# A change to a kernel

A Trainium2 kernel in raw Bass. Each change is traced through the code before it is run; then its result is given, and at the end why.

## The inputs

From the reference program:

~~~python
D_MODEL = 1024
BATCH = 1
SEQ = 256
DEPTH = 2
N_MIXERS = 2
N_MLSTM_LAYERS = (DEPTH + N_MIXERS - 1) // N_MIXERS
N_ATTN_LAYERS = DEPTH // N_MIXERS
MLSTM_HEADS = 4
MLSTM_QK_DIM = D_MODEL // (2 * MLSTM_HEADS)
MLSTM_V_DIM = D_MODEL // MLSTM_HEADS
MLSTM_CHUNK = 128
MLSTM_N_GATES = 4 * MLSTM_HEADS
MLSTM_IN_WIDTH = 2 * MLSTM_HEADS * MLSTM_QK_DIM + 2 * D_MODEL + MLSTM_N_GATES
FGATE_BIAS_LO = 3.0
FGATE_BIAS_HI = 6.0
ATTN_HEAD_DIM = 64
ATTN_Q_HEADS = D_MODEL // ATTN_HEAD_DIM
ATTN_KV_HEADS = 4
ATTN_GROUP = ATTN_Q_HEADS // ATTN_KV_HEADS
WINDOW = 128
ATTN_BLOCK = 128
ATTN_IN_WIDTH = (ATTN_Q_HEADS + 2 * ATTN_KV_HEADS) * ATTN_HEAD_DIM
ROPE_THETA = 10000.0
D_FF = -(-(8 * D_MODEL) // (3 * 256)) * 256
EPS = 1e-6
DEPTH_2 = 1
N_META = 16
BLOCK_Q = 128
RMS_EPS = 1e-6
MLA_HEADS = 16
MLA_Q_RANK = 256
MLA_KV_RANK = 128
MLA_NOPE_DIM = 64
MLA_ROPE_DIM = 32
MLA_V_DIM = 64
MLA_WIDTH = MLA_HEADS * MLA_V_DIM
FOX_HEADS = 16
FOX_HEAD_DIM = 64
def setup_inputs(seed=0):
    out = dict(first_inputs(seed))
    for name, value in second_inputs(seed + 1).items():
        if name != "x":
            out[name + "_2"] = value
    return out
def setup_inputs(seed=0):
    import zlib
    import numpy as np
    out = dict(_drawn_inputs(seed))
    spreads = {}
    factors = {'mlstm_norm_w': 3.129, 'attn_sink': 40.634, 'norm_ffn_w': 3.12}
    for name, (base, spread) in spreads.items():
        noise = np.random.default_rng([zlib.crc32(name.encode()), seed]).standard_normal(out[name].shape)
        drawn = base * np.exp(spread * noise) if base else spread * noise
        out[name] = __import__('jax').numpy.asarray(drawn.astype(out[name].dtype))
    for name, factor in factors.items():
        out[name] = (out[name] * factor).astype(out[name].dtype)
    return out
~~~

## The kernel

This version passes the check below. Parts that the changes do not touch are left out, as marked.

~~~python
from contextlib import ExitStack
import numpy as np
import concourse.bass as bass
from concourse import mybir
from concourse.alu_op_type import AluOpType as ALU
F32 = mybir.dt.float32
F32R = mybir.dt.float32r
I32 = mybir.dt.int32
ACT = mybir.ActivationFunctionType
AX = mybir.AxisListType.X
P = 128
R = 2
S = P * R
M = 16
L = M + S
D = 1024
KT = D // P
CH = 512
# ... lines 19 to 28 left out
C_AKV, C_AQ, C_AOUT = 19, 20, 22
C_C0, C_FK, C_FQ, C_FV, C_ZM, C_GA, C_BRM, C_ZF, C_GB, C_BRF, C_OUT = 35, 36, 38, 40, 42, 43, 46, 48, 49, 52, 54
# ... lines 31 to 81 left out
USE = acc_plan()
OUT_PARTS = ((0, slice(0, D)), (1, slice(0, CH)), (1, slice(CH, D)))
A_HALVES = {0: (C_AOUT, 0), 4: (C_AOUT, 1), 7: (C_AOUT + 1, 0)}
ST_TILES = {"x0": 8, "m_out": 8, "f0": 8, "x1": 8, "a_out": 8, "f1": 8, "u": 8, "cqkv": 3, "o_mla": 8, "o_fox": 8, "mixed": 8}
LAST = {("fk", 3): C_FK, ("fk", 7): C_FK + 1, ("fq", 3): C_FQ, ("fq", 7): C_FQ + 1}
for _name, _c in (("mv", C_MV), ("mout", C_MOUT), ("aout", C_AOUT), ("zm", C_ZM), ("brm", C_BRM),
                  ("ga", C_GA), ("zf", C_ZF), ("brf", C_BRF), ("gb", C_GB), ("out", C_OUT)):
    for _j in range(2):
        LAST[(_name, _j, 1)] = _c + _j * STRIDE.get(_name, 1)
for _j in range(2):
    LAST[("fv", _j, 2)] = C_FV + _j
del LAST[("brf", 1, 1)]
HALVES = {0: [(C_FK + 2, 0), (C_FK + 2, 1)]}
for _n, _keys in enumerate(RIDERS):
    if LAST.get(_keys[-1], N_CHUNKS) + 2 < N_CHUNKS and _n + 1 < 2 * NH:
        _c = LAST[_keys[-1]] + 2
        _at = _n + (len(_keys) == 2)
        HALVES.setdefault(_at, []).append((_c, 0))
        HALVES.setdefault(_at + (_c != C_FK + 3), []).append((_c, 1))
# ... lines 101 to 110 left out
def two_blocks(nc, w_main, w_side, params, rows, c_l0, c_l1, c_b2, ident_d, x_d, meta_d, pos_d, out_d):
    ctx = ExitStack()
    with ctx:
        def sb(name, shape, dt=F32):
            return ctx.enter_context(nc.sbuf_tensor(name, shape, dt))
        def sem(name):
            return ctx.enter_context(nc.semaphore(name))
        bank = [ctx.enter_context(nc.psum_tensor(f"bank{i}", [P, 512], F32)) for i in range(8)]
        acc, tp = bank[0:2], bank[2:4]
        sc_bank, as_bank = (bank[4], bank[3]), (bank[2], bank[3], bank[4], bank[6])
        def tp_bank(n):
            return bank[2] if ST["o_mla"] <= n < ST["o_fox"] + FOX_EARLY else tp[n % 2]
# ... lines 123 to 125 left out
        s_raw = sb("s_raw", [P, 2, D])
        s_hi = sb("s_hi", [P, 2, D], F32R)
        s_lo = sb("s_lo", [P, 2, D], F32R)
        h = sb("h", [P, R, D])
# ... lines 130 to 151 left out
        y_hi = s_hi[:, :, :].rearrange("p a b -> p (a b)").rearrange("p (k t) -> p k t", k=KT)
        y_lo = s_lo[:, :, :].rearrange("p a b -> p (a b)").rearrange("p (k t) -> p k t", k=KT)
# ... lines 154 to 157 left out
        XN = ar(4224, R, D)
        mqT, mkT, m_kn = ar(0, H0, S), ar(1024, H0, S), ar(2048, R, H0, DK)
        v_aug, o_gate = ar(6272, R, H0, VW), ar(8336, R, D)
# ... lines 161 to 176 left out
        cosT, sinT, a_o = ar(14720, S), ar(14976, S), ar(6272, R, D)
# ... lines 178 to 182 left out
        fkT, fqT, f_v, f_vm = ar(0, 8, L), ar(2176, 8, S), s_raw[:, :, :], ar(6272, D)
        kT, v_m, v_mm = ar(7296, NH, L), ar(11648, R, D), ar(13696, D)
        o_fox, y_mix = ar(7296, R, D), ar(9344, R, D)
# ... lines 186 to 188 left out
        meta_v = [v_mm[:, 0:CH], v_mm[:, CH:D], f_vm[:, 0:CH], f_vm[:, CH:D]]
# ... lines 190 to 193 left out
        out_sq = ar(11648, CH)
# ... lines 195 to 197 left out
        hm, um, m_tmp = ar(11904, D), ar(12928, D), ar(3328, KT, M)
        sq = ar(9840, D)
# ... lines 200 to 202 left out
        o_mla = XN
# ... lines 204 to 208 left out
        row_g = ar(6272, D)
        x_landed, w_first = [sem("x_landed0"), sem("x_landed1")], sem("w_first")
        q_hi_ok, q_lo_ok, r0_ok, r0_ps, gates_ps, mk_ps, mk_ok = (
            sem(n) for n in ("q_hi_ok", "q_lo_ok", "r0_ok", "r0_ps", "gates_ps", "mk_ps", "mk_ok"))
        w_landed = [sem("w_landed0"), sem("w_landed1")]
        w_hi_ok, w_lo_ok = sem("w_hi_ok"), sem("w_lo_ok")
        s_landed = [sem("s_landed0"), sem("s_landed1")]
        s_hi_ok, s_lo_ok, s_used = sem("s_hi_ok"), sem("s_lo_ok"), sem("s_used")
        acc_ready = [sem("acc_ready0"), sem("acc_ready1")]
        acc_free = [sem("acc_free0"), sem("acc_free1")]
        tp_ready, st_hi_ok, st_lo_ok = sem("tp_ready"), sem("st_hi_ok"), sem("st_lo_ok")
        xn_ready = sem("xn_ready")
        h_ready, h_half = sem("h_ready"), sem("h_half")
        av_ok = sem("av_ok")
        um_ok, um_ps, um_g, um_hi, um_lo, ru_ok, ru_ps, rrow_ok = (
            sem(n) for n in ("um_ok", "um_ps", "um_g", "um_hi", "um_lo", "ru_ok", "ru_ps", "rrow_ok"))
        hg_ok = sem("hg_ok")
        rs_ok, rb_ps = sem("rs_ok"), sem("rb_ps")
        ss_ok = sem("ss_ok")
        in_landed, meta_landed, c0_landed, c1_landed, c2_landed = (
            sem("in_landed"), sem("meta_landed"), sem("c0_landed"), sem("c1_landed"), sem("c2_landed"))
        pos_landed, rowg_landed = sem("pos_landed"), [sem("rowg_landed0"), sem("rowg_landed1")]
        silu_ok, g_tp, g_hi_ok, g_lo_ok = sem("silu_ok"), sem("g_tp"), sem("g_hi_ok"), sem("g_lo_ok")
        zero_ok = sem("zero_ok")
        out_landed = sem("out_landed")
# ... lines 234 to 236 left out
        gr_ok, fa_ok, fe_ok, rows_ok, hl_ok, mc_ps, mc_ok = (sem(n) for n in ("gr_ok", "fa_ok", "fe_ok", "rows_ok", "hl_ok", "mc_ps", "mc_ok"))
        kn_ps, kn_ok, bc_ps, t_ok, in_ps, ei_ok = (sem(n) for n in ("kn_ps", "kn_ok", "bc_ps", "t_ok", "in_ps", "ei_ok"))
        s0_ps, wt_ok, sd_ok, kw_ok, c_ps, c_ok, qi_ok = (sem(n) for n in ("s0_ps", "wt_ok", "sd_ok", "kw_ok", "c_ps", "c_ok", "qi_ok"))
        n_ps, rd_ok, hf_ok, n_done, hs_ok, va_ok = (sem(n) for n in ("n_ps", "rd_ok", "hf_ok", "n_done", "hs_ok", "va_ok"))
        og1_ok = sem("og1_ok")
        n_bank = (bank[6], bank[7], bank[4], bank[6])
        c_bank = (bank[5], bank[7])
        ang_ok, tab_ok, rot_ok, es_in, es_ok = (sem(n) for n in ("ang_ok", "tab_ok", "rot_ok", "es_in", "es_ok"))
        sc_ps, nm_ok, p_ok, pt_ps, pt_ok, ptm_ok, o_ps, o_ok = (
            sem(n) for n in ("sc_ps", "nm_ok", "p_ok", "pt_ps", "pt_ok", "ptm_ok", "o_ps", "o_ok"))
        k_ok, cum_ok = sem("k_ok"), sem("cum_ok")
        f_ps, f1_ok, f2_ok, ncum_ok, kpe_ps, kp_ok, kr_ps = (
            sem(n) for n in ("f_ps", "f1_ok", "f2_ok", "ncum_ok", "kpe_ps", "kp_ok", "kr_ps"))
# ... lines 250 to 256 stand in the diff
        @block.sync
        def _(sp):
            def main_half(c, g):
                dst = w_raw[:, g, :, :].rearrange("p k n -> p (k n)")
                sp.dma_start(dst, w_main[c, g]).then_inc(w_landed[g], 16)
            def main(c):
# ... lines 263 to 296 left out
            for c, units in ((C_FK, (U_K, U_V)), (C_FK + 1, (U_Q, U_Q + 1)), (C_FQ, (U_Q + 2,)), (C_FQ + 1, (U_Q + 3,))):
# ... lines 298 to 300 left out
            with sp.Fori(C_FV, N_CHUNKS) as c:
                main(c)
            out_rows = out_d.rearrange("(r p) d -> p r d", p=P)
            for i, (r, part) in enumerate(OUT_PARTS):
                sp.wait_ge(z_ok, Z_GATED + i + 1)
                sp.dma_start(out_rows[:, r, part], XN[:, r, part]).then_inc(out_landed, 16)
            sp.wait_ge(out_landed, 16 * len(OUT_PARTS))
        @block.gpsimd
        def _(pool):
# ... lines 310 to 319 left out
            for hh in range(H0):
# ... lines 321 to 335 left out
                n = USE[("mo", hh // 2, hh % 2)]
                pool.wait_ge(acc_free[n % 2], n // 2 + 1)
# ... lines 338 to 340 left out
            pool.dma_start(hm[0:M, :], meta_d).then_inc(meta_landed, 16)
            pool.dma_start(a_mask, c_l1.rearrange("p (r s) -> p r s", r=R)).then_inc(c1_landed, 16)
            pool.dma_start(pos_i[:, :], pos_d.to_broadcast([P, S])).then_inc(pos_landed, 16)
            pool.wait_ge(h_ready, 3)
            pool.dma_start(b2c, c_b2[:, 0:L + S]).then_inc(c2_landed, 16)
            pool.dma_start(b2k, c_b2[:, L + S:]).then_inc(c2_landed, 16)
# ... lines 347 to 357 stand in the diff
                pe.matmul(out, ah, bh, start=first, stop=False)
                pe.matmul(out, ah, bl, start=False, stop=False)
                return pe.matmul(out, al, bh, start=False, stop=last)
            def acc_wait(key):
                n = USE[key]
                if n >= 2:
                    pe.wait_ge(acc_free[n % 2], n // 2)
                return acc[n % 2]
            def done(ins, key):
                ins.then_inc(acc_ready[USE[key] % 2], 1)
            def tok_cols(t):
                return slice(0, P) if t == 2 else slice(M + t * P, M + (t + 1) * P)
            def part_a(c, key, t, k0, k1, sh=x_hi, sl=x_lo, n0=0, n1=CH, moved=0):
                bank_ = acc_wait(key) if k0 == 0 else acc[USE[key] % 2]
# ... lines 372 to 381 left out
            def part_meta(c, key, k0, k1):
                bank_ = acc_wait(key) if k0 == 0 else acc[USE[key] % 2]
# ... lines 384 to 391 left out
            def part_b(c, key, b, t0, k0=0, k1=KT):
                bank_ = acc_wait(key) if k0 == 0 else acc[USE[key] % 2]
# ... lines 394 to 400 left out
            def evacuated(*keys):
                for key in keys:
                    pe.wait_ge(acc_free[USE[key] % 2], USE[key] // 2 + 1)
# ... lines 404 to 432 left out
            def xn(r, k):
                return XN[:, r, k * P:(k + 1) * P]
# ... lines 435 to 440 left out
            def halves_tile(c, key, b0, k, to=None):
                bank_ = to
                if to is None:
                    bank_ = acc_wait(key) if k == 0 else acc[USE[key] % 2]
# ... lines 445 to 466 left out
            for k0 in (0, KT // 2):
                for i in range(2):
# ... lines 469 to 472 left out
                    elif i == 0:
                        pe.wait_ge(r0_ok, 1)
                        for r in range(R):
                            turned = pe.transpose(bank[4][:, r * P:(r + 1) * P], stat[:, 24 + r:25 + r].to_broadcast([P, P]), ident[:, :])
                        turned.then_inc(r0_ps, 1)
# ... lines 478 to 557 left out
            def m_out_tiles(k):
                for r in range(R):
                    part_a(C_MOUT, ("mout", 0, r), r, k, k + 1, sh=y_hi, sl=y_lo, moved=M)
# ... lines 561 to 569 left out
            mixer_rest("mout", C_MOUT, "f0", y_hi, y_lo)
            def ffn(layer, mixer, next_st):
                name, c0, u0 = f"ffn{layer}", C_FFN[layer], U_DOWN[layer]
                n0 = USE[(name, 0, 0)]
                def up(f, j, transposes):
                    slot = (c0 + j) % 2
                    for r in range(R):
                        b_ = (n0 + r) % 2
                        pe.wait_ge(acc_free[b_], (n0 + r) // 2 + f)
                        for k in range(KT):
# ... lines 580 to 584 left out
                            ins = mm3(acc[b_][:, :], x_hi[:, k, cols], x_lo[:, k, cols],
                                      w_hi[:, slot, k, :], w_lo[:, slot, k, :], k == 0, k == KT - 1)
                        ins.then_inc(acc_ready[b_], 1)
                def turn(f):
                    for r in range(R):
                        pe.wait_ge(acc_free[(n0 + r) % 2], (n0 + r) // 2 + f + 1)
# ... lines 591 to 628 left out
                def first(k, r):
# ... lines 630 to 632 left out
                    ins = mm3(acc[(n0 + r) % 2][:, :], x_hi[:, k, cols], x_lo[:, k, cols],
# ... lines 634 to 636 left out
                for r in range(R):
                    pe.wait_ge(acc_free[(n0 + r) % 2], (n0 + r) // 2)
# ... lines 639 to 662 left out
            def a_value_tiles(k):
                bank_ = acc_wait(("av",)) if k == 0 else acc[USE[("av",)] % 2]
# ... lines 665 to 716 left out
            def a_out_turn(k):
# ... lines 718 to 721 left out
                to_stationary("a_out", lambda r, k: a_o[:, r, k * P:(k + 1) * P], None, 0, ks=(k,))
            def a_out_tiles(k):
                st_wait("a_out", k)
                for r in range(R):
                    part_a(C_AOUT, ("aout", 0, r), r, k, k + 1, sh=y_hi, sl=y_lo, moved=M)
# ... lines 727 to 758 left out
            mixer_rest("aout", C_AOUT, "f1", y_hi, y_lo)
# ... lines 760 to 769 left out
            part_b(C_FK, ("fk", 0), 0, 0)
# ... lines 771 to 778 left out
            part_b(C_FK, ("fk", 1), 1, 0)
            pe.wait_ge(kp_ok, 1)
            pe.matmul(bank[6][:, 0:L], k_sum[0:64, :], kp[0:64, :], start=True, stop=True).then_inc(kr_ps, 1)
            part_b(C_FK, ("fk", 2), 2, 0)
# ... lines 783 to 786 left out
            part_b(C_FK, ("fk", 3), 3, 0, 0, KT // 2)
            cqkv_turn(2)
            part_b(C_FK, ("fk", 3), 3, 0, KT // 2, KT)
# ... lines 790 to 815 left out
            def mla_query(n):
                if n < 3:
                    b = acc_wait(("uq", n))
                else:
                    b = bank[2]
                    if n > 3:
                        pe.wait_ge(uq_ok, n - 3)
# ... lines 823 to 832 left out
                else:
                    ins.then_inc(uq_ps, 1)
# ... lines 835 to 870 left out
            def meta_turn(g):
                pe.wait_ge(mp_ok, GROUP * (g + 1))
                if g == 0:
                    pe.wait_ge(uq_ok, GROUP + 1)
                pe.wait_ge(st_lo_ok, (ST["o_mla"], ST["o_mla"] + 4, ST["o_mla"] + 8, ST["o_fox"] + FOX_EARLY)[g])
# ... lines 876 to 884 left out
            def spread(key):
                i = list(SPREADS.values()).index(key)
                pe.wait_ge(uq_ok, list(SPREADS)[i] + 1)
# ... lines 888 to 895 left out
            def rider(key, half):
                kind = key[0]
                if kind in ("fk", "fq"):
                    b = key[1]
                    c = (C_FK if kind == "fk" else C_FQ) + b // 4
                    part_b(c, key, b % 4, 0 if kind == "fk" else M)
                    return
                c = {"fv": C_FV, "zm": C_ZM, "brm": C_BRM, "ga": C_GA, "zf": C_ZF, "brf": C_BRF, "gb": C_GB,
                     "out": C_OUT}[kind] + key[1] * STRIDE.get(kind, 1)
                if kind == "fv" and key[2] == 0:
                    pe.wait_ge(xm_ok, 1)
                    part_meta(c, key, 4 * half, 4 * half + 4)
                    return
                t = key[2] - 1 if kind == "fv" else key[2]
                y = kind in ("brm", "brf")
                part_a(c, key, t, 4 * half, 4 * half + 4, sh=y_hi if y else x_hi, sl=y_lo if y else x_lo,
                       moved=M if y else 0)
            def riders(keys, half):
                if len(keys) == 2:
                    rider(keys[half], 0)
                elif keys:
                    rider(keys[0], half)
            def head_scores(n):
                if n < 3:
                    evacuated(("uq", n))
                else:
                    pe.wait_ge(uq_ok, n - 2)
# ... lines 923 to 933 left out
            def o_fox_turn(k):
                to_stationary("o_fox", lambda r, k: o_fox[:, r, k * P:(k + 1) * P], z_ok, 10, ks=(k,))
# ... lines 936 to 990 left out
            def o_fox_rows(r, k):
                return o_fox[:, r, k * P:(k + 1) * P]
            def mixed_rows(r, k):
                return y_mix[:, r, k * P:(k + 1) * P]
            y_tiles("o_fox", o_fox_rows, {FOX_EARLY: 12}, C_BRF, [("brf", 0, r) for r in range(R)], y_hi, y_lo, M, FOX_EARLY)
            for half in range(2):
                rider(("brf", 1, 0), half)
            to_stationary("mixed", mixed_rows, z_ok, 14, ks=range(2))
            for half in range(2):
# ... lines 1000 to 1005 stand in the diff
        def _(act):
            def split_main(c, slot):
                for g in range(2):
                    act.wait_ge(w_landed[g], 16 * c + 16)
                    act.activation(w_hi[:, slot, 4 * g:4 * g + 4, :], w_raw[:, g, :, :], ACT.Copy).then_inc(w_hi_ok, 1)
            def split_side(u, after=None):
                act.wait_ge(s_landed[u % 2], 16 * (u // 2 + 1))
                if after is not None:
                    act.wait_ge(acc_ready[USE[after] % 2], USE[after] // 2 + 1)
                act.activation(s_hi[:, u % 2, :], s_raw[:, u % 2, :], ACT.Copy).then_inc(s_hi_ok, 1)
            def acc_in(key):
                n = USE[key]
                act.wait_ge(acc_ready[n % 2], n // 2 + 1)
                return acc[n % 2]
            def freed(ins, key):
                ins.then_inc(acc_free[USE[key] % 2], 1)
                if key in LAST and [key] not in RIDERS and LAST[key] + 2 < N_CHUNKS:
                    split_main(LAST[key] + 2, LAST[key] % 2)
            def carry(out, key, width=CH, scale=1.0, rows=P):
                b = acc_in(key)
                freed(act.activation(out, b[0:rows, 0:width], ACT.Copy, scale=scale), key)
            def meta_in(out, rest, key, width):
                b = acc_in(key)
                act.activation(rest[0:M, 0:width], b[2 * M:3 * M, 0:width], ACT.Copy)
                act.activation(out, b[0:M, 0:width], ACT.Copy).then_inc(acc_free[USE[key] % 2], 1)
# ... lines 1031 to 1039 left out
            def sums(name, src, after, value, scratch=XN):
                act.wait_ge(after, value)
                for r in range(R):
                    ins = act.activation(scratch[:, r, :], src[:, r, :], ACT.Square, accum_out=stat[:, r:r + 1])
                ins.then_inc(ss_ok, 1)
# ... lines 1045 to 1054 left out
            def split_half(c, slot, g):
                act.wait_ge(w_landed[g], 16 * c + 16)
                act.activation(w_hi[:, slot, 4 * g:4 * g + 4, :], w_raw[:, g, :, :], ACT.Copy).then_inc(w_hi_ok, 1)
            act.wait_ge(zero_ok, 1)
            act.activation(stat[:, 30:31], stat[:, 30:31], ACT.Square)
# ... lines 1060 to 1062 left out
            for k in range(KT):
# ... lines 1064 to 1071 left out
                if k in (2, 3):
                    r = k - 2
                    ins = act.activation(XN[:, r, :], h[:, r, :], ACT.Square, accum_out=stat[:, r:r + 1])
                    if r:
                        ins.then_inc(ss_ok, 1)
            split_side(0)
            split_half(1, 1, 0)
            split_half(1, 1, 1)
# ... lines 1080 to 1083 left out
            acc_in(("mq", 1))
# ... lines 1085 to 1092 left out
            for c in range(2):
                for r in range(R):
# ... lines 1095 to 1098 left out
                    else:
                        key = ("mv", c, r)
                        act.activation(v_aug[:, r, 2 * c:2 * c + 2, 0:DV], acc_in(key)[:, :], ACT.Copy,
                                       scale=stat[:, 24 + r:25 + r]).then_inc(acc_free[USE[key] % 2], 1)
# ... lines 1103 to 1105 left out
            def squares(hh):
                act.wait_ge(n_done, 2 * hh + 2)
                for r in range(R):
                    ins = act.activation(m_sq[:, 4 * r + hh, :], XN[:, r, hh * DV:(hh + 1) * DV], ACT.Square,
                                         accum_out=stat[:, 4 * (hh // 2) + 2 * r + hh % 2:4 * (hh // 2) + 2 * r + hh % 2 + 1])
                if hh % 2:
                    ins.then_inc(ss_ok, 1)
            def gate_in_0(hh):
                key = ("mo", hh // 2, hh % 2)
                b = acc_in(key)
                freed(act.activation(o_gate[:, hh % 2, hh // 2 * CH:(hh // 2 + 1) * CH], b[:, :], ACT.Tanh,
                                     scale=half_0[:, hh % 2:hh % 2 + 1]), key)
            m2_tile = lambda k: y_hi[:, k, :]
            for hh in range(H0):
# ... lines 1120 to 1131 left out
                split_half(C_MO + 1 + hh // 2, 1 - hh // 2, hh % 2)
# ... lines 1133 to 1139 left out
                for r in range(R):
                    n = 4 * hh + 2 * r
                    act.wait_ge(rd_ok, 2 * hh + r + 1)
                    act.activation(XN[:, r, hh * DV:(hh + 1) * DV], n_bank[2 * r][:, 0:DV], ACT.Copy,
# ... lines 1144 to 1148 left out
            def mixer_out(name, c, ffn_st, gain):
                acc_in((name, 0, 1))
# ... lines 1151 to 1156 left out
                def square(r):
                    return act.activation(XN[:, r, :], h[:, r, :], ACT.Square, accum_out=stat[:, r:r + 1])
                tile(0, 1)
                acc_in((name, 1, 1))
# ... lines 1161 to 1166 left out
                square(1).then_inc(ss_ok, 1)
# ... lines 1168 to 1173 left out
                split_half(c + 3, slot, 1)
            mixer_out("mout", C_MOUT, "f0", "norm_ffn0")
            def ffn(layer, after):
                c0, u0, n0 = C_FFN[layer], U_DOWN[layer], USE[(f"ffn{layer}", 0, 0)]
                def gate(f):
                    for r in range(R):
                        act.wait_ge(acc_ready[(n0 + r) % 2], (n0 + r) // 2 + f + 1)
                        act.activation(ffn_nat[:, 0, r, :], acc[(n0 + r) % 2][:, 0:256], ACT.Silu,
                                       scale=stat[:, 24 + r:25 + r]).then_inc(silu_ok, 1)
                def turned(f, hi=ffh):
                    act.wait_ge(g_tp, FB * layer + f + 1)
                    act.activation(hi, bank[2][:, :].rearrange("p (k t) -> p k t", k=2), ACT.Copy).then_inc(g_hi_ok, 1)
                def block_(f, j, last=False, first=False):
                    if not first:
                        turned(f - 1)
# ... lines 1189 to 1191 left out
                    for s in range(2):
                        slot = (u0 + s) % 2
                        hi = s_hi[:, slot, :]
                        if last and s:
                            turned(f, last_gh)
# ... lines 1197 to 1205 left out
                turned(0)
                split_main(c0 + 2, c0 % 2)
                block_(1, 1, first=True)
                if layer == 0:
                    act.wait_ge(meta_landed, 16)
                    act.activation(um[0:M, :], hm[0:M, :], ACT.Square, accum_out=stat[0:M, 0:1]).then_inc(ss_ok, 1)
# ... lines 1212 to 1221 left out
                for g in range(2):
                    split_half(c0 + FB + 1, c0 % 2, g)
# ... lines 1224 to 1234 left out
            acc_in(("ak",))
            for g in range(2):
                split_half(C_AQ + 1, (C_AQ + 1) % 2, g)
# ... lines 1238 to 1257 left out
            for n in range(NH):
# ... lines 1259 to 1261 left out
                act.activation(a_pt[:, n % 2, :, :], bank[5][:, :].rearrange("p (a b) -> p a b", a=4), ACT.Copy).then_inc(pt_ok, 1)
                if n + NG - 1 < NH:
                    a_exps(n + NG - 1)
                if n in A_HALVES:
                    c, g = A_HALVES[n]
                    split_half(c, c % 2, g)
# ... lines 1268 to 1275 stand in the diff
            def u_():
                def square(row, col):
                    act.drain()
                    return act.activation(sq, row, ACT.Square, accum_out=stat[:, col:col + 1])
                gains = lambda k: gain_u[:, k:k + 1]
                split_st("u", x_tile(x_hi), gains, ks=range(4))
                act.wait_ge(h_ready, 4)
                square(h[:, 0, :], 0)
                split_st("u", x_tile(x_hi), gains, ks=(4,))
                square(h[:, 1, :], 1).then_inc(ss_ok, 1)
# ... lines 1286 to 1289 left out
                square(XN[:, 0, :], 2)
                split_st("u", x_tile(x_hi), gains, ks=(7,))
                square(XN[:, 1, :], 3).then_inc(ss_ok, 1)
# ... lines 1293 to 1299 left out
            for i in range(3):
                act.activation(cqn[:, i, 0:256], cn[:, i, 0:256], ACT.Square, accum_out=stat[:, i:i + 1])
                ins = act.activation(cqn[:, i, 256:384], cn[:, i, 256:384], ACT.Square, accum_out=stat[:, 3 + i:4 + i])
            ins.then_inc(ss_ok, 1)
            act.activation(stat[:, 31:32], stat[:, 31:32], ACT.Exp, scale=0.0)
            split_main(C_FK + 1, (C_FK + 1) % 2)
# ... lines 1306 to 1310 left out
            for p in range(0, 8, 2):
                if p % 4 < 2:
                    b = acc_in(("uk", p))
# ... lines 1314 to 1345 left out
            def gate_in(key):
                b = acc_in(key)
# ... lines 1348 to 1356 left out
                out = y_mix if key[0] == "ga" else XN
                freed(act.activation(out[:, key[2], key[1] * CH:(key[1] + 1) * CH], b[:, :], ACT.Tanh,
                                     scale=half_u[:, key[2]:key[2] + 1]), key)
            def turn_halves(n):
                for c, g in HALVES.get(n, ()):
                    split_half(c, c % 2, g)
            def rider(key):
                kind = key[0]
                if kind in ("fk", "fq"):
                    if key in LAST:
                        acc_in(key)
                elif kind == "fv":
                    if key[1:] == (0, 0):
                        act.wait_ge(s_lo_ok, N_UNITS)
                    cols = slice(key[1] * CH, (key[1] + 1) * CH)
                    if key[2] == 0:
                        meta_in(f_vm[0:M, cols], fv_rest, key, CH)
                    else:
                        carry(f_v[:, key[2] - 1, cols], key, scale=scale_u[:, key[2] - 1:key[2]])
                elif kind in ("brm", "brf"):
                    if key in LAST and LAST[key] + 2 < N_CHUNKS:
                        acc_in(key)
                        if [key] not in RIDERS:
                            split_main(LAST[key] + 2, LAST[key] % 2)
                elif kind == "out":
                    carry(o_fox[:, key[2], key[1] * CH:(key[1] + 1) * CH], key)
                else:
                    gate_in(key)
# ... lines 1385 to 1398 left out
            for n in range(2 * NH):
# ... lines 1400 to 1402 left out
                if len(keys) == 2:
                    rider(keys[0])
                if n == 2 * NH - 1:
                    meta_turned(GROUP_ENDS[n])
                if n in MLA_TURNS:
                    split_st("o_mla", lambda k: y_hi[:, k, :], ks=MLA_TURNS[n])
                if n in FOX_TURNS:
                    split_st("o_fox", lambda k: y_hi[:, k, :], ks=FOX_TURNS[n])
# ... lines 1411 to 1414 left out
                if keys:
                    rider(keys[-1])
                turn_halves(n)
                if n in (1, 5):
                    act.wait_ge(uq_ps, n // 4 * 4 + 1)
# ... lines 1420 to 1422 left out
            for g in range(2):
                split_half(C_BRF + 1, (C_BRF + 1) % 2, g)
            split_st("o_fox", lambda k: y_hi[:, k, :], ks=range(4, KT))
            for i, key in enumerate(TAIL_KEYS):
                if i == len(TAIL_KEYS) - 1:
                    split_st("mixed", x_tile(x_hi), lambda k: 0.5, ks=(0, 1))
                rider(key)
            acc_in(TAIL_KEYS[-1])
            split_both("mixed", lambda k: 0.5, C_OUT + 1, (C_OUT + 1) % 2, first=2)
            for c in range(2):
                for r in range(R):
# ... lines 1434 to 1442 stand in the diff
                for g in range(2):
                    dve.wait_ge(w_hi_ok, 2 * c + g + 1)
                    dve.tensor_tensor(w_lo[:, slot, 4 * g:4 * g + 4, :], w_raw[:, g, :, :],
                                      w_hi[:, slot, 4 * g:4 * g + 4, :], ALU.subtract).then_inc(w_lo_ok, 1)
            def rest_side(u):
                dve.wait_ge(s_hi_ok, u + 1)
# ... lines 1449 to 1452 left out
            def acc_in(key):
                n = USE[key]
                dve.wait_ge(acc_ready[n % 2], n // 2 + 1)
                return acc[n % 2]
            def rest_st(name, hi, lo, scale=None, a=M, ks=None):
                for k in range(ST_TILES[name]) if ks is None else ks:
                    n = ST[name] + k
                    dve.wait_ge(st_hi_ok, n + 1)
                    src = tp_bank(n)[:, a:L]
                    if scale is None:
                        ins = dve.tensor_tensor(lo(k), src, hi(k), ALU.subtract)
                    else:
                        ins = dve.scalar_tensor_tensor(out=lo(k), in0=src, scalar=scale(k), in1=hi(k),
                                                       op0=ALU.mult, op1=ALU.subtract)
                    ins.then_inc(st_lo_ok, 1)
            def rstd_steps(name, parts, rows=P, first=0, out=24):
                i, n = RMS[name], sum(w for w, _ in parts)
                dve.wait_ge(ss_ok, i + 1)
# ... lines 1471 to 1498 left out
            def rest_both(name, scale, c, slot, first=0, second=True, hi=None, lo=None):
                for k in range(first, KT):
                    rest_st(name, hi or x_tile(x_hi), lo or x_tile(x_lo), scale, ks=(k,))
# ... lines 1502 to 1508 left out
            def scaled_rows(src):
                for r in range(R):
                    ins = dve.tensor_scalar(XN[:, r, :], src[:, r, :], root_col(r), None, ALU.mult)
                return ins
            def rest_half(c, slot, g):
                dve.wait_ge(w_hi_ok, 2 * c + g + 1)
                dve.tensor_tensor(w_lo[:, slot, 4 * g:4 * g + 4, :], w_raw[:, g, :, :],
                                  w_hi[:, slot, 4 * g:4 * g + 4, :], ALU.subtract).then_inc(w_lo_ok, 1)
            dve.wait_ge(in_landed, 32)
            for k in range(KT):
                rest_st("x0", x_tile(x_hi), x_tile(x_lo), lambda k: pcol("norm_mix0", k), ks=(k,))
# ... lines 1520 to 1524 left out
            rest_half(1, 1, 0)
            rstd("x0", [(R, D)])
# ... lines 1527 to 1535 left out
            rest_half(1, 1, 1)
            for i in range(2):
                n = USE[("mq", i)]
                scaled_pair(mqT[:, 2 * i:2 * i + 2, :], acc_in(("mq", i)), DK ** -0.5, acc_free[n % 2])
# ... lines 1540 to 1580 left out
            rest_half(3, 1, 0)
            dve.drain()
            dve.tensor_scalar(rn, rm, -1.0, None, ALU.mult)
            rest_half(3, 1, 1)
# ... lines 1585 to 1605 left out
            def gated(pair):
                dve.wait_ge(og1_ok, 2 * pair + 2)
                for hh in (2 * pair, 2 * pair + 1):
                    for r in range(R):
                        xs = XN[:, r, hh * DV:(hh + 1) * DV]
# ... lines 1611 to 1614 left out
            m2_tiles = dict(hi=lambda k: y_hi[:, k, :], lo=lambda k: y_lo[:, k, :])
            def m_out_rest(ks):
                rest_st("m_out", scale=lambda k: pcol("mlstm_norm", k), ks=ks, **m2_tiles)
            dve.wait_ge(c0_landed, 16)
            dve.wait_ge(mc_ok, 1)
            for hh in range(H0):
# ... lines 1621 to 1638 left out
                if hh < H0 - 2:
                    rest_half(C_MO + 1, 1, hh)
                elif hh == H0 - 1:
                    rest_half(C_MO + 2, 0, 0)
                dve.drain()
                for r in range(R):
                    for d in range(2):
# ... lines 1646 to 1657 left out
                        else:
# ... lines 1659 to 1663 left out
                            xs = XN[:, r, hh * DV:(hh + 1) * DV]
# ... lines 1665 to 1676 left out
            def mixer_out(name, ch, ffn_st, gain):
                for c in range(2):
                    for r in range(R):
                        key = (name, c, r)
                        if (c, r) == (1, 1):
                            rest_st(ffn_st, x_tile(x_hi), x_tile(x_lo), lambda k: pcol(gain, k), ks=range(2))
                        b = acc_in(key)
                        hs = h[:, r, c * CH:(c + 1) * CH]
                        dve.tensor_tensor(hs, hs, b[:, :], ALU.add).then_inc(acc_free[USE[key] % 2], 1)
# ... lines 1686 to 1689 left out
                tile = lambda *ks: rest_st(ffn_st, x_tile(x_hi), x_tile(x_lo), lambda k: pcol(gain, k), ks=ks)
                slot, steps = (ch + 1) % 2, rstd_steps(ffn_st, [(R, D)])
# ... lines 1692 to 1732 left out
            def meta_rows():
                rstd("meta", [(1, D)], rows=M, out=28)
                dve.tensor_scalar(um[0:M, :], hm[0:M, :], stat[0:M, 28:29], None, ALU.mult).then_inc(um_ok, 1)
            def ffn(layer, first_tiles, after):
                c0, u0, n0 = C_FFN[layer], U_DOWN[layer], USE[(f"ffn{layer}", 0, 0)]
                def product(f, between=None):
                    for r in range(R):
                        if r and between is not None:
                            between()
                        b_ = (n0 + r) % 2
                        dve.wait_ge(silu_ok, 2 * FB * layer + 2 * f + r + 1)
                        dve.scalar_tensor_tensor(out=ffn_nat[:, 1, r, :], in0=acc[b_][:, 256:512], scalar=root_col(r),
                                                 in1=ffn_nat[:, 0, r, :], op0=ALU.mult, op1=ALU.mult).then_inc(acc_free[b_], 1)
                def turned(f, hi=ffh, lo=ffl):
# ... lines 1747 to 1749 left out
                def block_(f, j, last=False, first=False, between=None):
                    if not first:
                        turned(f - 1)
                    product(f, between)
                    if not last:
                        rest_main(c0 + f + 2, (c0 + j) % 2)
                    for s in range(2):
                        slot = (u0 + s) % 2
                        hi, lo = s_hi[:, slot, :], s_lo[:, slot, :]
                        if last and s:
                            turned(f, last_gh, last_gl)
# ... lines 1761 to 1767 left out
                turned(0)
                rest_main(c0 + 2, c0 % 2)
                block_(1, 1, first=True)
                block_(2, 2, between=angles if layer == 0 else None)
# ... lines 1772 to 1774 left out
                block_(FB - 2, 1, between=meta_rows if layer == 0 else None)
                block_(FB - 1, 2, last=True)
                rest_half(c0 + FB + 1, c0 % 2, 0)
# ... lines 1778 to 1790 left out
            def rotated(key, out):
                b = acc_in(key)
# ... lines 1793 to 1795 left out
                dve.tensor_tensor(a_sin, both, sin2, ALU.mult).then_inc(acc_free[USE[key] % 2], 1)
# ... lines 1797 to 1800 left out
            def x1_tiles(ks):
                rest_st("x1", x_tile(x_hi), x_tile(x_lo), lambda k: pcol("norm_mix1", k), ks=ks)
            def x1():
                x1_tiles((2, 3))
                rest_half(C_AQ, C_AQ % 2, 1)
                x1_tiles(range(4, KT))
                rstd("x1", [(R, D)])
# ... lines 1808 to 1815 left out
                n = USE[("av",)]
                dve.wait_ge(acc_free[n % 2], n // 2 + 1)
# ... lines 1818 to 1822 left out
            for g in range(2):
                rest_half(C_AQ + 1, (C_AQ + 1) % 2, g)
# ... lines 1825 to 1877 left out
            for j in range(NG):
                if j:
                    group_attended(j - 1)
                if j < NG - 1:
                    group_masked(j + 1)
                if j < 2:
                    rest_half(C_AOUT, C_AOUT % 2, j)
# ... lines 1885 to 1895 stand in the diff
                              g.rearrange("p (k t) -> p k t", t=1).to_broadcast([P, KT, M]), ALU.mult).then_inc(um_g, 1)
            dve.tensor_tensor(gain_u, g, pcol("norm_final", 0, KT), ALU.mult)
            dve.wait_ge(um_hi, 1)
            dve.tensor_tensor(x_lo[:, :, 0:M], m_tmp, x_hi[:, :, 0:M], ALU.subtract).then_inc(um_lo, 1)
            mixer_out("aout", C_AOUT, "f1", "norm_ffn1")
            def u_tiles(ks):
                rest_st("u", x_tile(x_hi), x_tile(x_lo), lambda k: gain_u[:, k:k + 1], ks=ks)
            def u_():
                u_tiles((2, 3))
                dve.wait_ge(rowg_landed[0], 16)
                for r in range(R):
# ... lines 1907 to 1915 stand in the diff
                dve.drain()
                dve.wait_ge(ss_ok, RMS["u"] + 1)
                dve.tensor_tensor(stat[:, 2:4], stat[:, 2:4], half_u, ALU.mult)
                dve.drain()
                rstd("u", [(R, D)], first=2)
# ... lines 1921 to 1926 stand in the diff
            dve.wait_ge(ru_ps, 1)
            dve.tensor_copy(r_row[:, M:L], bank[6][:, 0:S])
            dve.drain()
            def keys_scaled(b):
                bk = acc_in(("fk", b))
                dve.tensor_tensor(fkT[:, b, :], bk[:, 0:L], r_row, ALU.mult).then_inc(acc_free[USE[("fk", b)] % 2], 1)
            def queries_scaled(b):
                bk = acc_in(("fq", b))
                dve.scalar_tensor_tensor(out=fqT[:, b, :], in0=bk[:, 0:S], scalar=HD ** -0.5, in1=r_row[:, M:L],
                                         op0=ALU.mult, op1=ALU.mult).then_inc(acc_free[USE[("fq", b)] % 2], 1)
# ... lines 1937 to 1946 left out
            rest_half(C_FK + 1, (C_FK + 1) % 2, 0)
            keys_scaled(2)
            rest_st("cqkv", x_tile(cst_h, 0), x_tile(cst_l, 0), lambda k: pcol("q_norm", k), a=0)
# ... lines 1950 to 1955 left out
            for p in range(1, 8, 2):
                if p % 4 < 2:
                    b = acc_in(("uk", p))
# ... lines 1959 to 1963 left out
                ins.then_inc(acc_free[USE[("uk", p)] % 2] if p % 4 < 2 else uk_dve, 1)
            rest_side(U_Q)
            rest_half(C_FK + 1, (C_FK + 1) % 2, 1)
# ... lines 1967 to 1976 left out
            def query(n):
                if n < 3:
                    b, free = acc_in(("uq", n)), acc_free[USE[("uq", n)] % 2]
                else:
                    dve.wait_ge(uq_ps, n - 2)
                    b, free = bank[2], uq_ok
# ... lines 1983 to 1990 left out
            def gate(key):
# ... lines 1992 to 1999 left out
                if key in ZN:
                    i, z = ZN[key], acc[USE[key] % 2]
                    t = z_t[:, i % 2, :]
                    dve.wait_ge(th_ok, i + 1)
                    out = (o_mla if key[0] == "zm" else o_fox)[:, r, cols]
                    dve.scalar_tensor_tensor(out=t, in0=t, scalar=1.0, in1=z[:, :], op0=ALU.add,
                                             op1=ALU.mult).then_inc(acc_free[USE[key] % 2], 1)
# ... lines 2007 to 2011 left out
                b, y = acc_in(key), y_mix[:, r, cols]
                g = y if key[0] == "brm" else XN[:, r, cols]
                gate_key = ("ga" if key[0] == "brm" else "gb", c, r)
                dve.wait_ge(acc_free[USE[gate_key] % 2], USE[gate_key] // 2 + 1)
                ins = dve.scalar_tensor_tensor(out=g, in0=g, scalar=1.0, in1=b[:, :], op0=ALU.add, op1=ALU.mult)
                ins.then_inc(acc_free[USE[key] % 2], 1)
# ... lines 2018 to 2034 left out
            def group_out(g):
# ... lines 2036 to 2038 left out
                for r in range(R):
                    ins = dve.tensor_tensor((o_mla if g < 2 else o_fox)[:, r, cols].rearrange("p (a e) -> p a e", a=GROUP),
# ... lines 2041 to 2056 left out
            for r in range(R):
                dve.tensor_scalar(h[:, r, :], XN[:, r, :], fin_u[:, r:r + 1], None, ALU.mult)
# ... lines 2059 to 2064 left out
            for n in range(2 * NH):
# ... lines 2066 to 2080 left out
                dve.tensor_copy(pt[:, 0:384], bank[5][:, 0:384]).then_inc(pt_ok, 1)
                if n + 2 < NH or n in FOX_PAIRS:
                    head_masked(n + 2)
                if n in SPREADS:
                    spread(SPREADS[n])
                turned = ()
                if n in MLA_TURNS:
# ... lines 2088 to 2099 stand in the diff
                    take[keys[1][0]](keys[1][1])
# ... lines 2101 to 2106 stand in the diff
            group_out(2 * NH // GROUP - 1)
            for r in range(R):
                out = o_fox[:, r, CH:D]
                dve.scalar_tensor_tensor(out=out, in0=z_t[:, r, :], scalar=half_u[:, r:r + 1], in1=out, op0=ALU.mult,
                                         op1=ALU.mult).then_inc(z_ok, 1)
            rest_half(C_BRF + 1, (C_BRF + 1) % 2, 0)
            rest_st("o_fox", lambda k: y_hi[:, k, :], lambda k: y_lo[:, k, :], ks=range(4, KT))
            rest_half(C_BRF + 1, (C_BRF + 1) % 2, 1)
            for i, key in enumerate(TAIL_KEYS):
                if i == len(TAIL_KEYS) - 1:
                    rest_st("mixed", x_tile(x_hi), x_tile(x_lo), lambda k: 0.5, ks=(0, 1))
                gate(key)
                after_key(key)
            rest_both("mixed", lambda k: 0.5, C_OUT + 1, (C_OUT + 1) % 2, first=2)
            dve.wait_ge(rowg_landed[1], 16)
            def row_root():
                x, y, t = stat[:, 8:9], stat[:, 16:17], stat[:, 0:1]
                dve.tensor_scalar(x, t, 1.0 / D, EPS, ALU.mult, ALU.add)
                dve.drain()
                dve.tensor_scalar(y.bitcast(I32), x.bitcast(I32), -0.5, float(0x5F3759DF), ALU.mult, ALU.add)
                dve.tensor_scalar(x, x, -0.5, None, ALU.mult)
                for step in range(3):
                    dve.drain()
                    dve.scalar_tensor_tensor(out=t, in0=y, scalar=y, in1=x, op0=ALU.mult, op1=ALU.mult)
                    dve.drain()
                    dve.scalar_tensor_tensor(out=y if step < 2 else root_col(0), in0=t, scalar=1.5, in1=y, op0=ALU.add, op1=ALU.mult)
                dve.drain()
# ... lines 2134 to 2149 stand in the diff
                                                     in1=h[:, r, part], op0=ALU.mult, op1=ALU.add).then_inc(z_ok, 1)
def k_tiles(w):
    return w.reshape(-1, P, w.shape[1]).transpose(1, 0, 2)
def main_chunks(i):
    def cols(w, idx=None):
        w = w if idx is None else w[:, idx]
        n = w.shape[1]
        for a in range(0, n, CH):
            part = w[:, a:a + CH]
            if part.shape[1] < CH:
                part = np.concatenate([part, np.zeros((D, CH - part.shape[1]), part.dtype)], 1)
# ... lines 2161 to 2190 left out
def side_units(i):
    g = i["mlstm_w_in"][0][:, 3072:]
    gates = np.zeros((D, P), g.dtype)
    for q in range(4):
        gates[:, 32 * q:32 * q + H0] = g[:, q * H0:(q + 1) * H0]
    units = [k_tiles(gates).reshape(P, D)]
    for j in range(2):
        units += list(i["ffn_w_out"][j].reshape(2 * FB, P, D))
    kv = i["w_ukv_2"][0].reshape(P, NH, 2, HD)
    units += [kv[:, :, 0].reshape(P, D), kv[:, :, 1].reshape(P, D)]
# ... lines 2201 to 2204 left out
    for j in range(4):
        units.append(k_tiles(q[:, 4 * j:4 * j + 4].reshape(256, CH)).reshape(P, D))
# ... lines 2207 to 2245 left out
def kernel(**inputs):
# ... lines 2247 to 2250 left out
    rows = np.stack([np.broadcast_to(i["norm_final_w"], (P, D)), np.broadcast_to(i["post_norm_g_2"][0], (P, D))])
# ... lines 2252 to 2259 left out
    out = nc.dram_tensor("out_dram", (S, D), F32, kind="ExternalOutput").ap()
    two_blocks(nc, *aps, out)
    r = run_bass_kernel_spmd(nc, [arrays], core_ids=[0])
    return r.results[0]["out_dram"].reshape(1, S, D)
~~~

## The check

Each version is built for the chip and then run in the instruction-level simulator with its race detector on. The run must end, and the outputs must be finite and agree with the reference within bounds. A version can fail by a data race, a semaphore race, a deadlock, NaN or inf, wrong values, a read of memory that it has not written, or a refusal by the build. The simulator fills memory that was never written with NaN and refuses most reads of bytes that still belong to an earlier tile. The race detector takes semaphore waits and drains, with what follows from them, as order. Queue order serves between TensorE's matmuls and transposes, except in the row-tile case below; on another engine it does not order a compute instruction's write after an earlier compute instruction's read, whatever the distance. It also counts as data races, when nothing orders them, two engines on one PSUM bank and 32-partition quadrant, reads included; two matmuls from different row tiles of one tiling mode into one bank and quadrant; and two Pool instructions in which different Q7 cores both read or both write the same 16 partitions, the cores being counted from each operand's start partition. A wait on an engine's compute instruction covers its earlier compute instructions. Most reads of SBUF or PSUM bytes last written under another tensor's name are refused, padding included.

## Change 1, to the kernel above

~~~diff
--- before.py
+++ after.py
@@ -250,7 +250,7 @@
         th_ok, z_ok, meta_part, xm_ok = sem("th_ok"), sem("z_ok"), sem("meta_part"), sem("xm_ok")
         vm_ok, uk_ps, uk_act, uk_dve = sem("vm_ok"), sem("uk_ps"), sem("uk_act"), sem("uk_dve")
         mp_ok, og_ps, og_ok, rep_ok, vu_ok = sem("mp_ok"), sem("og_ps"), sem("og_ok"), sem("rep_ok"), sem("vu_ok")
-        uq_ps, uq_ok, pm_ok = sem("uq_ps"), sem("uq_ok"), sem("pm_ok")
+        uq_ps, uq_ok, sq_ok = sem("uq_ps"), sem("uq_ok"), sem("sq_ok")
         sp_ps, sp_ok, mt_ps, mt_ok = sem("sp_ps"), sem("sp_ok"), sem("mt_ps"), sem("mt_ok")
         uk_bank = {2: bank[5], 3: bank[7]}
         A1, A2, A3 = 0, NH, 2 * NH
@@ -347,11 +347,6 @@
             pool.dma_start(row_g, rows[0]).then_inc(rowg_landed[0], 16)
             pool.wait_ge(og_ok, 4)
             pool.dma_start(row_g, rows[1]).then_inc(rowg_landed[1], 16)
-            pool.wait_ge(rowg_landed[1], 16)
-            for r in range(R):
-                n = USE[("out", 1, r)]
-                pool.wait_ge(acc_free[n % 2], n // 2 + 1)
-                pool.tensor_tensor(XN[:, r, CH:D], o_fox[:, r, CH:D], row_g[:, CH:D], ALU.mult).then_inc(pm_ok, 1)
         @block.tensor
         def _(pe):
             def mm3(out, ah, al, bh, bl, first, last):
@@ -1000,6 +995,7 @@
                 rider(("brf", 1, 1), half)
             y_tiles("mixed", mixed_rows, {4: 16}, C_OUT, [("out", 0, r) for r in range(R)], x_hi, x_lo, 0, 2)
             for r in range(R):
+                pe.wait_ge(sq_ok, r + 1)
                 for half in range(2):
                     rider(("out", 1, r), half)
         @block.scalar
@@ -1268,8 +1264,7 @@
                 if n >= NH - NG:
                     i = n - (NH - NG)
                     split_st("a_out", lambda k: y_hi[:, k, :], ks=(2 * i, 2 * i + 1))
-                    if i == 1:
-                        split_half(C_AOUT + 1, (C_AOUT + 1) % 2, 1)
+            split_half(C_AOUT + 1, (C_AOUT + 1) % 2, 1)
             act.wait_ge(um_g, 1)
             act.activation(x_hi[:, :, 0:M], m_tmp, ACT.Copy).then_inc(um_hi, 1)
             mixer_out("aout", C_AOUT, "f1", "norm_ffn1")
@@ -1434,9 +1429,7 @@
                     act.drain()
                     ins = act.activation(out_sq, acc_in(("out", c, r))[:, :], ACT.Square,
                                          accum_out=stat[:, 2 + 2 * r + c:3 + 2 * r + c])
-                    if c == 1:
-                        ins.then_inc(ss_ok, 1)
-                    rider(("out", c, r))
+                    ins.then_inc(ss_ok if c else sq_ok, 1)
         @block.vector
         def _(dve):
             def rest_main(c, slot):
@@ -1885,11 +1878,10 @@
                     rotated(("aq", 2 + j), aqT[:, 2 + j, :, :])
                 elif j == 2:
                     rest_half(C_AOUT + 1, (C_AOUT + 1) % 2, 0)
-            rest_st("a_out", lambda k: y_hi[:, k, :], lambda k: y_lo[:, k, :], ks=range(4))
-            rest_half(C_AOUT + 1, (C_AOUT + 1) % 2, 1)
-            rest_st("a_out", lambda k: y_hi[:, k, :], lambda k: y_lo[:, k, :], ks=(4, 5))
+            rest_st("a_out", lambda k: y_hi[:, k, :], lambda k: y_lo[:, k, :], ks=range(6))
             group_attended(NG - 1)
             rest_st("a_out", lambda k: y_hi[:, k, :], lambda k: y_lo[:, k, :], ks=(6, 7))
+            rest_half(C_AOUT + 1, (C_AOUT + 1) % 2, 1)
             dve.wait_ge(um_ps, 1)
             g = pcol("pre_norm", 0, KT)
             dve.tensor_tensor(m_tmp, bank[6][:, 0:KT * M].rearrange("p (k t) -> p k t", k=KT),
@@ -1907,9 +1899,7 @@
                     dve.tensor_tensor(XN[:, r, :], h[:, r, :], row_g, ALU.mult).then_inc(hg_ok, 1)
                     u_tiles((4 + r,))
                 next_sides(1, (0,))
-                u_tiles((6,))
-                rest_half(C_FK, C_FK % 2, 1)
-                u_tiles((7,))
+                u_tiles((6, 7))
                 rstd("fin", [(R, D)])
                 dve.tensor_copy(fin_u, stat[:, 24:26])
                 dve.tensor_tensor(half_u, stat[:, 24:26], stat[:, 24:26], ALU.mult)
@@ -1921,6 +1911,7 @@
                 dve.tensor_tensor(scale_u, fin_u, stat[:, 24:26], ALU.mult)
                 dve.drain()
                 dve.tensor_scalar(half_u, scale_u, 0.5, None, ALU.mult).then_inc(ru_ok, 1)
+                rest_half(C_FK, C_FK % 2, 1)
                 next_sides(1, (1,))
             ffn(1, u_tiles, u_)
             dve.memset(r_row[:, 0:M], 1.0)
@@ -2088,12 +2079,11 @@
                     turned = [("o_mla", k) for k in MLA_TURNS[n]]
                 if n in FOX_TURNS:
                     turned = [("o_fox", k) for k in FOX_TURNS[n]]
-                for name, k in turned[0:1]:
+                for name, k in turned:
                     rest_st(name, lambda k: y_hi[:, k, :], lambda k: y_lo[:, k, :], ks=(k,))
                 for c, g in HALVES.get(n - 1, ()):
-                    rest_half(c, c % 2, g)
-                for name, k in turned[1:]:
-                    rest_st(name, lambda k: y_hi[:, k, :], lambda k: y_lo[:, k, :], ks=(k,))
+                    if (c, g) != (C_FV, 1):
+                        rest_half(c, c % 2, g)
                 if n and n % GROUP == 0:
                     group_out(n // GROUP - 1)
                 if len(keys) == 2:
@@ -2101,6 +2091,8 @@
                 elif keys:
                     gate(keys[-1])
                     after_key(keys[-1])
+                if (C_FV, 1) in HALVES.get(n, ()):
+                    rest_half(C_FV, C_FV % 2, 1)
                 if n in (1, 5):
                     rest_side(U_Q + 2 + n // 4)
             head_root(2 * NH - 1)
@@ -2134,16 +2126,14 @@
             for c in range(2):
                 half = slice(c * CH, (c + 1) * CH)
                 for r in range(R):
+                    key = ("out", c, r)
+                    dve.tensor_tensor(XN[:, r, half], acc_in(key)[:, :], row_g[:, half], ALU.mult).then_inc(acc_free[USE[key] % 2], 1)
                     if c == 0:
-                        n = USE[("out", c, r)]
-                        dve.wait_ge(acc_free[n % 2], n // 2 + 1)
-                        dve.tensor_tensor(XN[:, r, half], o_fox[:, r, half], row_g[:, half], ALU.mult)
                         continue
                     dve.wait_ge(ss_ok, RMS[f"post{r}"] + 1)
                     dve.tensor_tensor(stat[:, 0:1], stat[:, 2 + 2 * r:3 + 2 * r], stat[:, 3 + 2 * r:4 + 2 * r], ALU.add)
                     dve.drain()
                     row_root()
-                    dve.wait_ge(pm_ok, r + 1)
                     for rr, part in OUT_PARTS:
                         if rr == r:
                             dve.scalar_tensor_tensor(out=XN[:, r, part], in0=XN[:, r, part], scalar=root_col(0),
~~~

### Trace

**Step 1. The hunks in order.**
- H1: semaphore `pm_ok` is replaced by `sq_ok`.
- H2: Pool loses the product `XN[:, r, CH:D] = o_fox * row_g`, with its waits on `rowg_landed[1]` and `acc_free` and its increment of `pm_ok`.
- H3: PE waits `sq_ok >= r + 1` before each `("out", 1, r)` group; banks `acc[0]`, `acc[1]`.
- H4: ACT moves `split_half(C_AOUT + 1, ..., 1)` behind the head loop; `w_hi`, `w_hi_ok`.
- H5: the final ACT `Square` increments `ss_ok` (c = 1) or `sq_ok` (c = 0); `rider(("out", c, r))` goes, and with it the copy into `o_fox` and its increment of `acc_free`.
- H6: DVE moves `rest_half(C_AOUT + 1, ..., 1)` behind the `a_out` tiles 6 and 7.
- H7, H8: DVE moves `rest_half(C_FK, ..., 1)` to the end of `u_`.
- H9: all `turned` tiles precede the `rest_half` calls; `(C_FV, 1)` is skipped there.
- H10: `rest_half(C_FV, ..., 1)` runs in trip n instead of n + 1.
- H11: DVE reads `acc_in(key)` directly from PSUM, writes `XN[:, r, half]` and increments `acc_free`.
- H12: the DVE wait on `pm_ok` goes.

**Step 2. Who reads the `("out", 0, 0)` bank now (H5, H11)?**
PE writes the group in `y_tiles("mixed", ..., C_OUT, [("out", 0, r) ...])`. Its readiness is counted on `acc_ready[USE[key] % 2]`. With n = `USE[("out", 0, 0)]`, both engines have the same `acc_in`: a wait on `acc_ready[n % 2] >= n // 2 + 1`, returning `acc[n % 2]`.

ACT reads it in `act.activation(out_sq, acc_in(("out", c, r))[:, :], ACT.Square, ...)`. DVE now reads it in `dve.tensor_tensor(XN[:, r, half], acc_in(key)[:, :], row_g[:, half], ALU.mult)`. Each access covers `[128, 512]` fp32, that is the whole 2 KiB bank on all four quadrants.

Before the change DVE never touched this bank. ACT squared it, copied it to `o_fox` through `carry`, and DVE read the SBUF copy after `acc_free`.

**Step 3. Does anything order the two reads for c = 0, r = 0?**
DVE's waits in front of its read are: the `st_hi_ok` and `w_hi_ok` waits within `rest_both("mixed", ...)`, `rowg_landed[1] >= 16`, and `acc_ready`. The first two are raised by ACT's `split_both("mixed", ...)`, which comes before ACT's final loop. They cover ACT instructions earlier than the `Square`, not the `Square`. `rowg_landed[1]` comes from a Pool DMA behind `og_ok >= 4`, unrelated to the `Square`.

The `Square` increments `sq_ok`. The only wait on `sq_ok` is PE's in H3. DVE never waits on it.

In the other direction, ACT's `Square` is preceded by `act.drain()` and `acc_in`. The drain orders ACT's own instructions only. The DVE read increments `acc_free`, on which ACT's final loop has no wait.

So two engines are released by one `acc_ready` value and read one bank and quadrant with no order between them. The check counts that as a data race, reads included. The Trainium skill, "PSUM — Partial Sum Buffer", states that a ScalarE read against a VectorE read of one bank and quadrant raises `PSUM_COLLISION` and can return wrong data.

**Step 4. The other three trips.**
- (0, 1): the same pattern on this key's bank. DVE `continue`s after (0, 0) with no wait; ACT only drains. Unordered again.
- (1, 0): PE waits `sq_ok >= 1`, writes, raises `acc_ready`. Both engines read. DVE's `dve.wait_ge(ss_ok, RMS["post0"] + 1)` stands after its PSUM read, so it does not order that read against the `Square`.
- (1, 1): DVE has waited on `post0` only, which covers the `Square` of (1, 0). The `Square` of (1, 1) and the DVE read are unordered.

All four keys carry the conflict.

**Step 5. Is the PE overwrite in H3 safe?**
`acc_plan` is left out. If the four keys are consecutive, n to n + 3, then (1, r) reuses the bank of (0, r). `part_a` with `k0 == 0` calls `acc_wait`, which for n + 2 waits `acc_free[n % 2] >= n // 2 + 1`. DVE's read of (0, 0) supplies that increment. `sq_ok >= r + 1` covers ACT's read of (0, r), since ACT increments once for (0, 0) and once for (0, 1). Both readers are then ordered before the overwrite. The counts hold: one `acc_free` increment per key, now from DVE; `ss_ok` still gains two. No cycle arises, because the c = 0 reads wait on nothing that follows H3.

**Step 6. Waits lost with H2, H5 and H12; operands.**
`dve.wait_ge(rowg_landed[1], 16)` precedes the loop, so `row_g` has landed. The new instruction has one PSUM input, one SBUF input and an fp32 SBUF output, which is legal on DVE. `XN[:, r, CH:D]` is now written by DVE and later read by DVE; `dve.drain()` and the drains in `row_root()` stand between. The write over `XN` follows earlier gate traffic: DVE's `gate` waits on `acc_free` of the `gb` key, covering ACT's `Tanh` writes, and DVE's `acc_ready` wait reaches back through PE's `mixed` transposes, which wait on `z_ok`. The increments of `z_ok` lie partly in lines 2007 to 2011 and 2018 to 2034, left out. The store still waits on `z_ok`, raised by the last DVE instruction.

**Step 7. H4 and H6: a deadlock on the `C_AOUT + 1` half?**
`C_AOUT + 1` = 23, g = 1: DVE waits `w_hi_ok >= 2 * 23 + 1 + 1 = 48`. ACT issues the halves (22, 0), (22, 1), (23, 0) at n = 0, 4, 7, giving 45, 46, 47, and (23, 1) behind the loop gives 48. The order of increments is unchanged. ACT's `a_out` tiles 0 to 7 precede it, and DVE's `rest_st` of those tiles precedes its wait. PE's `a_out_tiles` use chunk 22 only in the printed lines; chunk 23 belongs to `mixer_rest`. PE's weight waits are left out. The printed lines show no cycle.

**Step 8. H7 and H8.**
`C_FK` = 36, g = 1 waits `w_hi_ok >= 74`. Only `u_tiles((7,))`, the `rstd` steps and the `ru_ok` increment move ahead of it; no other `rest_half` is printed in between, so `w_lo_ok` keeps its order. PE first uses the chunk at `part_b(C_FK, ("fk", 0), 0, 0)`. ACT's lines 1286 to 1289 and 1293 to 1299 and SP's `main` are left out, so a cycle cannot be tested there.

**Step 9. H9 and H10.**
`C_FV` = 40 = `C_FQ + 2`, so `HALVES` holds (40, 0) at `_at` and (40, 1) at `_at + 1`, as 40 differs from `C_FK + 3` = 39. DVE runs (40, 0) in trip `_at + 1` through `HALVES.get(n - 1)`, and (40, 1) later in that same trip: 81, then 82. In trip `_at + 2` it is skipped, so it runs once. ACT issues it at `turn_halves(n)` of trip `_at + 1`, after `rider(keys[-1])`; DVE waits after its own rider work. An inversion of `w_lo_ok` needs another half listed ahead of (40, 1) in that entry; `RIDERS` is left out. For `turned`, ACT's `split_st` of trip n precedes `turn_halves(n)`, and the halves of n − 1 were issued earlier, so the new DVE order waits on nothing later.

**Step 10. Forecast.**
The moved splits show no fault in the printed lines, though parts of their context are left out and they run earlier. The tail shows a fault present on every schedule: ACT's `Square` and DVE's `tensor_tensor` read the same PSUM bank and quadrants with only `acc_ready` in common, first at `("out", 0, 0)`. `sq_ok` orders PE behind ACT but not DVE against ACT. The build should succeed, and the run is expected to fail with a data race, a PSUM bank conflict between ScalarE and VectorE.

Verdict before the run: it fails with a data race (chance of passing: 4 in 100).

### Result

The version failed with a data race.

~~~text
PsumBankConflict: PSUM bank conflict (core 0): Activation READ(bank0) and the earlier DVE READ(bank0) both use PSUM bank 0, partitions 0-31, and nothing orders them: the earlier instruction is DVE instruction #1052 and engine Activation is only synchronized with DVE instructions through #1049.
Prior Instruction I-8313 : DVE TensorTensor wait:S[acc_ready0]>=66 out=[dt.float32@arena_set+4224:[[17232, 128], [1, 512]]] in=[dt.float32@bank0_set:[[512, 128], [1, 512]], dt.float32@arena_set+6272:[[17232, 128], [1, 512]]] op=AluOpType.mult  update:S[acc_free0]++1
Current Instruction I-6373 : ACT Activation wait:S[acc_ready0]>=66 out=[dt.float32@arena_set+11648:[[17232, 128], [1, 512]], dt.float32@stat_set+2:[[32, 128], [1, 1]]] in=[dt.float32@bank0_set:[[512, 128], [1, 512]], 0, 1, 0] func=ActivationFunctionType.Square  update:S[sq_ok]++1
~~~

## Trying a fix

Steps 3 and 4 already found this. The message's DVE TensorTensor I-8313 and ACT Square I-6373 both wait only for acc_ready0 >= 66 and read bank0; ACT is synchronized with DVE through #1049, short of #1052. DVE needs ACT's completion before every PSUM read: sq_ok for c = 0, ss_ok for c = 1.

~~~diff
--- before.py
+++ after.py
@@ -2128,8 +2128,11 @@
                 for r in range(R):
                     key = ("out", c, r)
+                    if c == 0:
+                        dve.wait_ge(sq_ok, r + 1)
+                    else:
+                        dve.wait_ge(ss_ok, RMS[f"post{r}"] + 1)
                     dve.tensor_tensor(XN[:, r, half], acc_in(key)[:, :], row_g[:, half], ALU.mult).then_inc(acc_free[USE[key] % 2], 1)
                     if c == 0:
                         continue
-                    dve.wait_ge(ss_ok, RMS[f"post{r}"] + 1)
                     dve.tensor_tensor(stat[:, 0:1], stat[:, 2 + 2 * r:3 + 2 * r], stat[:, 3 + 2 * r:4 + 2 * r], ALU.add)
                     dve.drain()
~~~

All four Squares now precede the matching DVE reads. Each ACT drain orders the next sq_ok increment after the counted one, and ACT waits on nothing from DVE's final reads except through PE's c = 1 groups, whose c = 0 releases come first, so no cycle forms. Increment counts stay unchanged. A fault hidden by the first report, perhaps in left-out lines, is the remaining risk; the reported instructions belong to the tail, which makes one less likely. Chance of passing: 91 in 100.

The patched version passed the check.

The passing run confirms the order: each `Square` now precedes DVE's read of the same bank. That cures the fault (the patched version was not run on a chip). Direct reads from PSUM stay; given up is the overlap of two reads of one bank, which is not allowed. If the four keys are consecutive in `acc_plan`, which is left out, PE's `pe.wait_ge(sq_ok, r + 1)` is likely redundant now, as the `acc_free` increment that PE waits for follows the `Square`; no run tested removing it.

## Why change 1 failed

The rule comes from the Trainium skill, "PSUM — Partial Sum Buffer": two engines may not use one bank and quadrant at once, reads included. The `Square` also stands in the first kernel, where ACT alone read these results from PSUM and the other engines read `o_fox` after `acc_free`.

A chip would be harmed when the reads overlap: that page reports `PSUM_COLLISION` and mostly wrong read data (not run).

The trace in hindsight. Step 3 decided it. Step 2's "DVE never touched this bank" is false as worded: DVE reads the `acc` banks in `mixer_out` and `product`; it holds for the `out` keys. Step 1 (H7, H8) puts the moved `rest_half(C_FK, ..., 1)` at the end of `u_`, but `next_sides(1, (1,))` still follows it there. Step 8's "Only" is too narrow: the copy into `fin_u` and the products into `half_u` and `scale_u` also come ahead of that `rest_half` now. The counts 45 to 48, 74, 81 and 82 recount correctly.

Step 4's conflicts on the other three keys were not shown by a run of their own; the patched version orders all four. Step 5 guessed consecutive keys without `acc_plan`; the message gives n = 130 for the first key alone. Steps 6 to 9 rested on left-out lines (`z_ok` increments, PE's weight waits, `main`, `RIDERS`). The patched version keeps the moved splits and passed, which settles steps 7 to 9 for the simulator.

To carry over. When a copy out of PSUM is removed so that ScalarE and VectorE both read a matmul result directly, check whether the two reads touch one bank and quadrant; if they do, semaphore waits must order one after the other, directly or through another engine. A shared wait on the producer's semaphore releases both together onto the same bank and quadrant.
